# A change to a kernel

A Trainium2 kernel in Tile for eight cores. Each change is traced through the code before it is run; then its result is given, and at the end why.

## The reference

~~~python
import jax, jax.numpy as jnp
from jax import lax
import numpy as np
D_MODEL = 1024
BATCH = 1
SEQ = 1024
DEPTH = 1
GRID_W = 64
D_MIX = D_MODEL
D_CONV = D_MIX // 2
D_ATTN = D_MIX - D_CONV
HEAD_DIM = 64
N_HEADS = D_ATTN // HEAD_DIM
CONV_WIDTH = 31
NA_ROWS = 8
NA_COLS = 16
D_FF = -(-8 * D_MODEL // (3 * 256)) * 256
D_IN = 2 * D_CONV + 3 * D_ATTN
EPS = 1e-6
kernel_name = "hybrid_conformer_conv_neighbourhood_attn_block"
def rms_norm(x, g):
    xf = x.astype(jnp.float32)
    y = xf * lax.rsqrt(jnp.mean(xf * xf, axis=-1, keepdims=True) + EPS)
    return (y * g.astype(jnp.float32)).astype(x.dtype)
def layer_norm(x, g, b):
    xf = x.astype(jnp.float32)
    mu = jnp.mean(xf, axis=-1, keepdims=True)
    xc = xf - mu
    y = xc * lax.rsqrt(jnp.mean(xc * xc, axis=-1, keepdims=True) + EPS)
    return (y * g.astype(jnp.float32) + b.astype(jnp.float32)).astype(x.dtype)
def conformer_conv(a, gate, dw_kernel, dw_bias, ln_g, ln_b):
    u = a * jax.nn.sigmoid(gate)
    pad = CONV_WIDTH // 2
    y = lax.conv_general_dilated(
        u, dw_kernel[:, None, :], window_strides=(1,), padding=[(pad, pad)],
        dimension_numbers=("NWC", "WIO", "NWC"), feature_group_count=u.shape[-1])
    y = y + dw_bias
    y = layer_norm(y, ln_g, ln_b)
    return jax.nn.silu(y)
def neighbourhood_attention(q, k, v, rpb):
    B, S, H, Dh = q.shape
    rows = S // GRID_W
    kh = min(NA_ROWS, rows)
    kw = NA_COLS
    qg = q.reshape(B, rows, GRID_W, H, Dh)
    kg = k.reshape(B, rows, GRID_W, H, Dh)
    vg = v.reshape(B, rows, GRID_W, H, Dh)
    cols = jnp.arange(GRID_W)
    col_start = jnp.clip(cols - kw // 2, 0, GRID_W - kw)
    col_idx = col_start[:, None] + jnp.arange(kw)[None, :]
    col_bias_idx = col_idx - cols[:, None] + (NA_COLS - 1)
    scale = Dh ** -0.5
    def row_block(r):
        row_start = jnp.clip(r - kh // 2, 0, rows - kh)
        q_r = lax.dynamic_index_in_dim(qg, r, axis=1, keepdims=False)
        k_rows = lax.dynamic_slice_in_dim(kg, row_start, kh, axis=1)
        v_rows = lax.dynamic_slice_in_dim(vg, row_start, kh, axis=1)
        k_win = k_rows[:, :, col_idx]
        v_win = v_rows[:, :, col_idx]
        s = jnp.einsum("bqhd,brqchd->bhqrc", q_r, k_win,
                       preferred_element_type=jnp.float32) * scale
        row_bias_idx = row_start + jnp.arange(kh) - r + (NA_ROWS - 1)
        bias = rpb[:, row_bias_idx][:, :, col_bias_idx]
        s = s + jnp.transpose(bias, (0, 2, 1, 3))[None].astype(jnp.float32)
        p = jax.nn.softmax(s, axis=(-2, -1))
        return jnp.einsum("bhqrc,brqchd->bqhd", p.astype(v_win.dtype), v_win)
    out = lax.map(row_block, jnp.arange(rows))
    return jnp.moveaxis(out, 0, 1).reshape(B, S, H * Dh)
def setup_float32(seed: int = 0) -> dict:
    key = jax.random.key(0)
    ks = jax.random.split(key, 16)
    f32 = jnp.float32
    n = lambda k, shape, s: (jax.random.normal(k, shape, f32) * s).astype(f32)
    return {
        "x": n(ks[0], (BATCH, SEQ, D_MODEL), 1.0),
        "norm1_g": 1.0 + n(ks[1], (DEPTH, D_MODEL), 0.02),
        "w_in": n(ks[2], (DEPTH, D_MODEL, D_IN), D_MODEL ** -0.5),
        "q_norm_g": 1.0 + n(ks[3], (DEPTH, HEAD_DIM), 0.02),
        "k_norm_g": 1.0 + n(ks[4], (DEPTH, HEAD_DIM), 0.02),
        "rpb": n(ks[5], (DEPTH, N_HEADS, 2 * NA_ROWS - 1, 2 * NA_COLS - 1), 0.1),
        "dw_kernel": n(ks[6], (DEPTH, CONV_WIDTH, D_CONV), CONV_WIDTH ** -0.5),
        "dw_bias": n(ks[7], (DEPTH, D_CONV), 0.02),
        "conv_ln_g": 1.0 + n(ks[8], (DEPTH, D_CONV), 0.02),
        "conv_ln_b": n(ks[9], (DEPTH, D_CONV), 0.02),
        "w_out": n(ks[10], (DEPTH, D_MIX, D_MODEL), D_MIX ** -0.5),
        "norm2_g": 1.0 + n(ks[11], (DEPTH, D_MODEL), 0.02),
        "w_gate": n(ks[12], (DEPTH, D_MODEL, D_FF), D_MODEL ** -0.5),
        "w_up": n(ks[13], (DEPTH, D_MODEL, D_FF), D_MODEL ** -0.5),
        "w_down": n(ks[14], (DEPTH, D_FF, D_MODEL), D_FF ** -0.5),
    }
def reference_float32(x, norm1_g, w_in, q_norm_g, k_norm_g, rpb, dw_kernel, dw_bias,
              conv_ln_g, conv_ln_b, w_out, norm2_g, w_gate, w_up, w_down):
    B, S, _ = x.shape
    splits = [D_CONV, 2 * D_CONV, 2 * D_CONV + D_ATTN, 2 * D_CONV + 2 * D_ATTN]
    for l in range(DEPTH):
        h = rms_norm(x, norm1_g[l])
        z = h @ w_in[l]
        a, gate, q, k, v = jnp.split(z, splits, axis=-1)
        conv_out = conformer_conv(a, gate, dw_kernel[l], dw_bias[l],
                                  conv_ln_g[l], conv_ln_b[l])
        q = rms_norm(q.reshape(B, S, N_HEADS, HEAD_DIM), q_norm_g[l])
        k = rms_norm(k.reshape(B, S, N_HEADS, HEAD_DIM), k_norm_g[l])
        v = v.reshape(B, S, N_HEADS, HEAD_DIM)
        attn_out = neighbourhood_attention(q, k, v, rpb[l])
        mix = jnp.concatenate([conv_out, attn_out], axis=-1)
        x = x + mix @ w_out[l]
        h = rms_norm(x, norm2_g[l])
        x = x + (jax.nn.silu(h @ w_gate[l]) * (h @ w_up[l])) @ w_down[l]
    return x
_drawn_inputs = setup_float32
def setup_float32(seed=0):
    import zlib
    import numpy as np
    out = dict(_drawn_inputs(seed))
    spreads = {}
    factors = {'norm1_g': 5.151,
     'q_norm_g': 8.0,
     'k_norm_g': 8.0,
     'rpb': 5.783,
     'dw_bias': 11.391,
     'conv_ln_g': 19.796,
     'conv_ln_b': 19.197,
     'norm2_g': 4.093}
    for name, (base, spread) in spreads.items():
        noise = np.random.default_rng([zlib.crc32(name.encode()), seed]).standard_normal(out[name].shape)
        drawn = base * np.exp(spread * noise) if base else spread * noise
        out[name] = __import__('jax').numpy.asarray(drawn.astype(out[name].dtype))
    for name, factor in factors.items():
        out[name] = (out[name] * factor).astype(out[name].dtype)
    return out
def setup_inputs():
    return {k: jnp.asarray(v).astype(jnp.bfloat16) for k, v in setup_float32(0).items()}
def reference(**inputs):
    out = reference_float32(**{k: v.astype(jnp.float32) for k, v in inputs.items()})
    return jax.tree.map(lambda v: v.astype(jnp.bfloat16), out)
~~~

## The kernel

This version passes the check below.

~~~python
import numpy as np
import ml_dtypes
import concourse.bass as bass
from concourse import mybir
from concourse.libnrt import (
    PhysicalAddress,
    get_dma_mask_from_physical,
    logical_to_physical_core_id,
)
G = [list(range(8))]
BF = mybir.dt.bfloat16
F32 = mybir.dt.float32
ACT = mybir.ActivationFunctionType
ALU = mybir.AluOpType
AX = mybir.AxisListType
POOL = mybir.EngineType.Pool
SP = mybir.EngineType.SP
AE = mybir.EngineType.Activation
EPS = 1e-6
NEG = -1e30
def input_shard_spec():
    every = ("core_a", "core_b", "hbm")
    return {
        "rpb": (None, every, None, None),
        "dw_kernel": (None, None, every),
        "dw_bias": (None, every),
        "w_gate": (None, None, "hbm"),
        "w_up": (None, None, "hbm"),
        "w_down": (None, None, "hbm"),
    }
def phys(arm, r):
    lg = arm.logical
    return logical_to_physical_core_id(lg - lg % 8 + r, arm.node_id_4 & 1, trn_type="TRN2")
def route(arm, r):
    dst = phys(arm, r)
    pa = PhysicalAddress.from_phys(dst, node_id=arm.node_id_4)
    return dict(
        pid=pa.pnc,
        routing_id=arm.pa.rid,
        dma_engine_mask=get_dma_mask_from_physical(arm.pa.phys, dst),
    )
def n_inc(arm, src, dst):
    return bin(get_dma_mask_from_physical(phys(arm, src), phys(arm, dst))).count("1")
def bc(ap, dims):
    return bass.AP(tensor=ap.tensor, offset=ap.offset, ap=[list(ap.ap[0])] + [list(d) for d in dims])
def constants():
    ident = np.eye(128, dtype=np.float32)
    p = np.arange(128)
    jbig = (p[:, None] + np.arange(248)[None, :] == 183).astype(np.float32)
    blk = (p[:, None] // 64 == p[None, :] // 64).astype(np.float32)
    i2 = (p[:, None] % 64 == np.arange(64)[None, :]).astype(np.float32)
    qr, qc = p // 8, p % 8
    st = np.clip(qr - 4, 0, 8)
    kr = np.arange(16)
    row = np.where((kr[None] >= st[:, None]) & (kr[None] < st[:, None] + 8), 0.0, NEG)
    u = np.arange(24)
    col = np.where((u[None] >= qc[:, None]) & (u[None] <= qc[:, None] + 15), 0.0, NEG)
    rest = np.concatenate([jbig, blk, i2, row, col], axis=1).astype(np.float32)
    return ident.astype(ml_dtypes.bfloat16), rest.astype(ml_dtypes.bfloat16)
def kernel(tc, ins, outs):
    nc = tc.nc
    x, w_in, out = ins["x"][0], ins["w_in"][0], outs[0][0]
    c_ident, c_rest = constants()
    d_ident = nc.inline_tensor(c_ident, name="c_ident")
    d_rest = nc.inline_tensor(c_rest, name="c_rest")
    with tc.sbuf_pool(name="sb", bufs=1) as sb, tc.psum_pool(name="ps", bufs=4) as psA, \
            tc.psum_pool(name="pt", bufs=2) as psB, tc.psum_pool(name="pa", bufs=2) as psC, \
            tc.sbuf_pool(name="wk", bufs=2) as wk:
        early_cm = tc.sbuf_pool(name="early", bufs=1)
        early = early_cm.__enter__()
        def E(shape, dt, name):
            return early.tile(shape, dt, name=name)
        def T(shape, dt, name):
            return sb.tile(shape, dt, name=name)
        def PA(shape, dt, name):
            return psA.tile(shape, dt, name=name, tag="a")
        def PB(shape, dt, name):
            return psB.tile(shape, dt, name=name, tag="b")
        def PC(shape, dt, name):
            return psC.tile(shape, dt, name=name, tag="c")
        ident = T([128, 128], BF, "ident")
        rest = T([128, 248 + 128 + 64 + 16 + 24], BF, "rest")
        jbig, blk1 = rest[:, 0:248], rest[:, 248:376]
        i2, rowm, colm = rest[:, 376:440], rest[:, 440:456], rest[:, 456:480]
        xt = [E([128, 1024], BF, f"xt{j}") for j in range(8)]
        win = E([128, 8, 5, 64], BF, "win")
        prg = T([8, 128], BF, "prg")
        prm = T([53, 128], BF, "prm")
        f2 = T([128, 24], BF, "f2")
        wo = T([128, 8, 1024], BF, "wo")
        xown = T([128, 1024], BF, "xown")
        wg = T([128, 8, 1408], BF, "wg")
        wu = T([128, 8, 1408], BF, "wu")
        hT = E([128, 8, 1024], BF, "hT")
        mixc = T([128, 4, 128], BF, "mixc")
        mixa = T([128, 4, 128], BF, "mixa")
        x2res = T([128, 2, 512], BF, "x2res")
        h2o = T([128, 8, 128], BF, "h2o")
        h2p = T([128, 8, 128], BF, "h2p")
        rp2 = T([128, 128], F32, "rp2")
        act = T([128, 11, 256], BF, "act")
        actp = T([128, 11, 256], BF, "actp")
        fin = T([128, 8, 1024], BF, "fin")
        ACTP = [(0, 4), (4, 8), (8, 11)]
        with tc.collective(
            replica_groups=G,
            shared_outs=[mixc[:], mixa[:], x2res[:], h2p[:], rp2[:], actp[:], fin[:]],
            sems=11,
        ) as cc:
            s_c, s_a, s_h, s_x, s_r = cc.sems[0:5]
            s_act = cc.sems[5:8]
            s_f = cc.sems[8:11]
            xv = x.rearrange("(r cb c) d -> cb r c d", r=16, cb=8)
            wiv = w_in.rearrange("(k p) (g n) -> p k g n", p=128, g=5)
            def ld(o, i):
                return nc.sync.dma_start(out=o, in_=i)
            def ldw(g):
                ld(win[:, :, g, :], wiv[:, :, g, bass.ds(pid * 64, 64)])
            ld(xt[0][:], xv[0])
            nc.scalar.dma_start(out=ident[:], in_=d_ident[:, :])
            nc.scalar.dma_start(out=prg[:], in_=ins["norm1_g"][0].rearrange("(k p) -> k p", p=128))
            nc.scalar.preload_act_table_set("natural_log_exp_and_others")
            ld(xt[1][:], xv[1])
            pid = nc.sync.partition_id()
            ldw(0)
            ldw(1)
            ld(xt[2][:], xv[2])
            ld(xt[3][:], xv[3])
            ldw(2)
            ldw(3)
            ld(xt[4][:], xv[4])
            ld(xt[5][:], xv[5])
            ld(xt[6][:], xv[6])
            ld(xt[7][:], xv[7])
            ldw(4)
            par = nc.sync.snap(pid % 2)
            opar = nc.sync.snap(1 - par)
            nc.vector.memset(prm[:], 0.0)
            nc.vector.memset(f2[:], 0.0)
            def ldq(o, i):
                return nc.gpsimd.dma_start(out=o, in_=i)
            ldq(rest[:], d_rest[:, :])
            rp = ins["rpb"][0, 0]
            ldq(f2[0:120, :], bass.AP(tensor=rp.tensor, offset=rp.offset, ap=[[31, 15], [1, 8], [1, 24]]))
            for h in range(2):
                ldq(prm[0:1, 64 * h:64 * h + 64], ins["q_norm_g" if h == 0 else "k_norm_g"][:, :])
                ldq(prm[1:2, 64 * h:64 * h + 64], ins["dw_bias"][:, :])
            ldq(prm[2 + 2:2 + 33, 0:64], ins["dw_kernel"][0])
            ldq(prm[2 + 1:2 + 32, 64:128], ins["dw_kernel"][0])
            ldq(prm[36:44, :], ins["norm2_g"][0].rearrange("(k p) -> k p", p=128))
            for i, nm in enumerate(("conv_ln_g", "conv_ln_b")):
                ldq(prm[44 + 4 * i:48 + 4 * i, :], ins[nm][0].rearrange("(r a p) -> a r p", r=8, a=4))
            wov = ins["w_out"][0].rearrange("(h r a p) n -> h a r p n", h=2, r=8, a=4)
            for h in range(2):
                for a in range(4):
                    ld(wo[:, 4 * h + a, :], wov[h, a])
            ld(xown[:], x.rearrange("(p c) d -> c p d", c=8)[bass.ds(pid, 1)].squeeze(0))
            gv = ins["w_gate"][0].rearrange("(k p) n -> p k n", p=128)
            uv = ins["w_up"][0].rearrange("(k p) n -> p k n", p=128)
            FFC = [(0, 256), (256, 640), (640, 1024), (1024, 1408)]
            def ld_ff(c):
                lo, hi = FFC[c]
                ld(wg[:, :, lo:hi], gv[:, :, lo:hi])
                ld(wu[:, :, lo:hi], uv[:, :, lo:hi])
            def ld_ff_after(c):
                lo = FFC[c][0]
                nc.gpsimd.memset(wg[0:1, 0, lo:lo + 2], 0.0)
                nc.gpsimd.memset(wu[0:1, 0, lo:lo + 2], 0.0)
                ld_ff(c)
            ld_ff(0)
            epsb = T([128, 1], F32, "epsb")
            nc.vector.memset(epsb[:], EPS)
            avg = T([128, 128], BF, "avg")
            nc.vector.memset(avg[:], 1.0 / 512)
            ones_v = T([128, 8, 128], BF, "ones_v")
            nc.vector.memset(ones_v[:, :, 64:128], 1.0)
            qT = T([128, 1024], BF, "qT")
            kT = T([128, 1024], BF, "kT")
            nc.vector.memset(qT[64:128, :], 0.0)
            nc.vector.memset(kT[64:128, :], 0.0)
            U = T([128, 528], BF, "U")
            nc.vector.memset(U[:, 0:8], 0.0)
            nc.vector.memset(U[:, 520:528], 0.0)
            gcol = T([128, 8], F32, "gcol")
            pcol = T([128, 53], F32, "pcol")
            ssq = T([128, 8], F32, "ssq")
            lnx = T([128, 8], F32, "lnx")
            rx = T([128, 8], F32, "rx")
            rxb = T([128, 8], BF, "rxb")
            ecol = T([128, 8], BF, "ecol")
            gq = T([128, 1], F32, "gq")
            gk = T([128, 1], F32, "gk")
            M = T([128, 17, 2, 64], BF, "M")
            kp = T([128, 34], BF, "kp")
            bedge = T([128, 3, 128], BF, "bedge")
            bint = T([128, 3, 128], BF, "bint")
            def xtile(j):
                pt = PB([128, 8, 128], BF, f"xT{j}")
                for k in range(8):
                    nc.tensor.transpose(pt[:, k, :], xt[j][:, 128 * k:128 * k + 128], ident[:])
                nc.vector.tensor_copy(out=hT[:, :, 128 * j:128 * j + 128], in_=pt[:])
            def xsq(j):
                sq = wk.tile([128, 1024], BF, name=f"sq{j}", tag="sq", bufs=1)
                nc.scalar.activation(sq[:], xt[j][:], ACT.Square, accum_out=ssq[:, j:j + 1])
            def xgram(j, pg):
                for k in range(8):
                    hs = hT[:, k, 128 * j:128 * j + 128]
                    nc.tensor.matmul(pg[:], lhsT=hs, rhs=hs, start=(k == 0), stop=(k == 7))
            def xdiag(j, pg):
                dg = wk.tile([128, 128], BF, name=f"dg{j}", tag="dg", bufs=1)
                nc.vector.scalar_tensor_tensor(dg[:], pg[:], 1.0, ident[:], ALU.mult, ALU.mult,
                                               accum_out=ssq[:, j:j + 1])
            def stats(h):
                c = slice(4 * h, 4 * h + 4)
                nc.scalar.activation(lnx[:, c], ssq[:, c], ACT.Ln, bias=epsb[:], scale=1.0 / 1024)
                nc.scalar.activation(rx[:, c], lnx[:, c], ACT.Exp, scale=-0.5)
                nc.vector.tensor_scalar(ecol[:, c], ssq[:, c], 64 * EPS / 1024, 64 * EPS * EPS, ALU.mult, ALU.add)
                nc.vector.tensor_copy(out=rxb[:, c], in_=rx[:, c])
            def z_mm(pz, g, h, c0=0, c1=512):
                for k in range(8):
                    nc.tensor.matmul(
                        pz[:, c0:c1], lhsT=win[:, k, g:g + 2, :].rearrange("p a b -> p (a b)"),
                        rhs=hT[:, k, 512 * h + c0:512 * h + c1], start=(k == 0), stop=(k == 7))
            def qk_sq(h, pz):
                sq = wk.tile([128, 512], BF, name=f"qsq{h}", tag="qsq")
                nc.scalar.activation(sq[:], pz[:], ACT.Square)
                return sq
            def qk_ss(h, sq):
                pss = (PA if h == 0 else PB)([128, 512], F32, f"qss{h}")
                nc.tensor.matmul(pss[:], lhsT=blk1, rhs=sq[:], start=True, stop=False)
                for j in range(4):
                    nc.tensor.matmul(pss[:, 128 * j:128 * j + 128], lhsT=bc(ecol[:, 4 * h + j:4 * h + j + 1], [(0, 128)]),
                                     rhs=ident[:], start=False, stop=(j == 3))
                return pss
            def qk_rs(h, pss):
                R = wk.tile([128, 512], F32, name=f"qR{h}", tag="f512", bufs=4)
                nc.scalar.activation(R[:], pss[:], ACT.Ln, scale=1.0 / 64)
                nc.scalar.activation(R[:], R[:], ACT.Exp, scale=-0.5)
                return R
            def qk_ap(h, pz, R):
                sl = slice(512 * h, 512 * h + 512)
                nc.vector.scalar_tensor_tensor(qT[0:64, sl], pz[0:64, :], gq[0:64, :], R[0:64, :], ALU.mult, ALU.mult)
                nc.vector.scalar_tensor_tensor(kT[0:64, sl], pz[64:128, :], gk[64:128, :], R[64:128, :], ALU.mult, ALU.mult)
            def r_bcast(h, defer=False, eng="act"):
                pR = PC([128, 4, 128], F32, f"pR{h}")
                for j in range(4):
                    nc.tensor.matmul(pR[:, j, :], lhsT=bc(rxb[:, 4 * h + j:4 * h + j + 1], [(0, 128)]),
                                     rhs=ident[:], start=True, stop=True)
                def copy():
                    Rs = wk.tile([128, 512], F32, name=f"Rs{h}", tag="f512", bufs=4)
                    if eng == "act":
                        nc.scalar.activation(Rs[:], pR[:].rearrange("p a b -> p (a b)"), ACT.Copy)
                    else:
                        nc.vector.tensor_copy(out=Rs[:], in_=pR[:].rearrange("p a b -> p (a b)"))
                    return Rs
                return copy if defer else copy()
            def ag_pre(h, pz, Rs, defer=False):
                zn = wk.tile([128, 512], F32, name=f"zn{h}", tag="f512", bufs=4)
                nc.vector.tensor_tensor(zn[:], pz[:], Rs[:], ALU.mult)
                e = wk.tile([64, 512], F32, name=f"sg{h}", tag="sg")
                nc.vector.tensor_scalar(e[:], zn[64:128, :], -43.0, None, ALU.max)
                def sig():
                    nc.scalar.activation(e[:], e[:], ACT.Exp, scale=-1.0)
                    nc.scalar.activation(e[:], e[:], ACT.Ln, bias=1.0)
                    nc.scalar.activation(e[:], e[:], ACT.Exp, scale=-1.0)
                if defer:
                    sig.tile = e
                    return zn, sig
                sig()
                return zn, e
            def ag_post(h, zn, e):
                av = zn[0:64, :].rearrange("p (cb r c t) -> p t cb r c", cb=4, r=16, t=2)
                rv = e[:].rearrange("p (cb r c t) -> p t cb r c", cb=4, r=16, t=2)
                for t in range(2):
                    uv_ = U[64 * t:64 * t + 64, 8:520].rearrange("p (r cb c) -> p cb r c", r=16, cb=8)
                    nc.vector.tensor_tensor(uv_[:, 4 * h:4 * h + 4], av[:, t], rv[:, t], ALU.mult)
            def z_v(h):
                pv = PB([128, 4, 64], F32, f"zv{h}")
                for j in range(4):
                    for k in range(8):
                        nc.tensor.matmul(
                            pv[:, j, :], lhsT=hT[:, k, 512 * h + 128 * j:512 * h + 128 * j + 128],
                            rhs=win[:, k, 4, :], start=(k == 0), stop=(k == 7))
                nc.vector.tensor_tensor(ones_v[:, 4 * h:4 * h + 4, 0:64], pv[:],
                                        bc(rx[:, 4 * h:4 * h + 4], [(1, 4), (0, 64)]), ALU.mult)
            srca = T([64, 8, 128], BF, "srca")
            po = [None, None]
            live = {}
            def attn_s(j):
                lo, hi = max(j - 1, 0), min(j + 2, 8)
                n = hi - lo
                s = PA([128, 384], F32, f"s{j}")
                nc.tensor.matmul(s[:, 0:128 * n], lhsT=qT[:, 128 * j:128 * j + 128],
                                 rhs=kT[:, 128 * lo:128 * hi], start=True, stop=True)
                bt = bint[:] if 0 < j < 7 else (bedge[:, 1:3] if j == 0 else bedge[:, 0:2])
                nm = wk.tile([128, 1], F32, name=f"nm{j}", tag="nm", bufs=3)
                sb_ = wk.tile([128, 384], F32, name=f"sb{j}", tag="sbias", bufs=3)
                nc.vector.tensor_tensor_reduce(sb_[:, 0:128 * n], s[:, 0:128 * n], bt.rearrange("p a b -> p (a b)"),
                                               scale=-1.0, scalar=3e38, op0=ALU.add, op1=ALU.min, accum_out=nm[:])
                p = wk.tile([128, 384], BF, name=f"p{j}", tag="p", bufs=3)
                nc.scalar.activation(p[:, 0:128 * n], sb_[:, 0:128 * n], ACT.Exp, bias=nm[:], scale=-1.0)
                live[j] = (p, lo, n)
            def attn_t(j):
                p, lo, n = live[j]
                pt = PB([128, 3, 128], BF, f"pT{j}")
                for b in range(n):
                    nc.tensor.transpose(pt[:, b, :], p[:, 128 * b:128 * b + 128], ident[:])
                ptb = wk.tile([128, 3, 128], BF, name=f"ptb{j}", tag="ptb")
                nc.vector.tensor_copy(out=ptb[:, 0:n], in_=pt[:, 0:n])
                live[j] = (ptb, lo, n)
            def attn_v(j):
                ptb, lo, n = live[j]
                h, i = j // 4, j % 4
                if i == 0:
                    po[h] = PC([128, 4, 128], F32, f"po{h}")
                for b in range(n):
                    nc.tensor.matmul(po[h][:, i, :], lhsT=ones_v[:, lo + b, :], rhs=ptb[:, b, :],
                                     start=(b == 0), stop=(b == n - 1))
            def attn_r(h):
                rc = wk.tile([64, 512], F32, name=f"orc{h}", tag="sg")
                nc.scalar.activation(rc[:], po[h][64:128].rearrange("p a b -> p (a b)"), ACT.Ln)
                nc.scalar.activation(rc[:], rc[:], ACT.Exp, scale=-1.0)
                return rc
            def attn_w(h, rc):
                nc.vector.tensor_tensor(
                    srca[:].rearrange("p c (r b) -> p b r c", b=8)[:, 4 * h:4 * h + 4],
                    po[h][0:64].rearrange("p b (r c) -> p b r c", c=8),
                    rc[:].rearrange("p (b r c) -> p b r c", b=4, c=8), ALU.mult)
            def win_scale(eng, g0, g1):
                for k in range(8):
                    eng.tensor_scalar(win[:, k, g0:g1], win[:, k, g0:g1], gcol[:, k:k + 1], 1.0, ALU.mult, ALU.mult)
            ENG = mybir.EngineType
            with tc.manual_schedule(engines={ENG.PE, ENG.Activation, ENG.DVE, ENG.Pool, ENG.SP}):
                pw = PC([128, 128], F32, "pw")
                def warm(n):
                    for _ in range(n):
                        nc.tensor.matmul(pw[:], lhsT=avg[:], rhs=avg[:], start=True, stop=True)
                warm(22)
                pp = PC([128, 64], BF, "pp")
                xtile(0)
                xsq(0)
                nc.tensor.transpose(pp[:, 56:64], prg[:, :], ident[0:8, 0:8])
                nc.vector.tensor_copy(out=gcol[:], in_=pp[:, 56:64])
                xtile(1)
                xsq(1)
                win_scale(nc.vector, 0, 2)
                warm(14)
                pza0 = PA([128, 512], F32, "zag0")
                z_mm(pza0, 0, 0, 0, 256)
                xtile(2)
                xsq(2)
                xtile(3)
                xsq(3)
                win_scale(nc.gpsimd, 2, 4)
                win_scale(nc.gpsimd, 4, 5)
                stats(0)
                z_mm(pza0, 0, 0, 256, 512)
                Rs0 = r_bcast(0, eng="dve")
                xtile(4)
                xsq(4)
                zn0, e0 = ag_pre(0, pza0, Rs0, defer=True)
                xtile(5)
                xsq(5)
                xsq(6)
                nc.tensor.transpose(pp[:, 0:53], prm[:, :], ident[0:53, 0:53])
                nc.vector.tensor_copy(out=pcol[:], in_=pp[:, 0:53])
                nc.vector.tensor_scalar(gq[:], pcol[:, 0:1], 0.125, None, ALU.mult)
                nc.vector.tensor_copy(out=gk[:], in_=pcol[:, 0:1])
                nc.gpsimd.tensor_copy(out=kp[:], in_=pcol[:, 2:36])
                for t in range(2):
                    kv = kp[:].rearrange("p (d t) -> p d t", t=2)[:, :, 1 - t]
                    nc.gpsimd.tensor_tensor(
                        M[:, :, t, :], bc(i2, [(0, 17), (1, 64)]),
                        bc(kv, [(2, 17), (0, 64)]), ALU.mult)
                pzq0 = PA([128, 512], F32, "zqk0")
                z_mm(pzq0, 2, 0)
                xtile(6)
                xsq(7)
                stats(1)
                e0()
                xtile(7)
                pza1 = PA([128, 512], F32, "zag1")
                z_mm(pza1, 0, 1, 0, 256)
                Rs1 = r_bcast(1, eng="dve")
                z_mm(pza1, 0, 1, 256, 512)
                pb = PC([128, 16, 24], F32, "pb")
                for kr in range(16):
                    nc.tensor.matmul(pb[:, kr, :], lhsT=jbig[:, 120 - 8 * kr:248 - 8 * kr], rhs=f2[:], start=True, stop=True)
                ag_post(0, zn0, e0.tile)
                zn1, e1 = ag_pre(1, pza1, Rs1, defer=True)
                for b in range(3):
                    nc.vector.tensor_tensor(
                        bedge[:, b, :].rearrange("p (r c) -> p r c", r=16),
                        pb[:, :, 8 * b:8 * b + 8], bc(rowm, [(1, 16), (0, 8)]), ALU.add)
                for b in range(3):
                    nc.vector.tensor_tensor(
                        bint[:, b, :].rearrange("p (r c) -> p r c", r=16),
                        bedge[:, b, :].rearrange("p (r c) -> p r c", r=16),
                        bc(colm[:, 8 * b:8 * b + 8], [(0, 16), (1, 8)]), ALU.add)
                sq0 = qk_sq(0, pzq0)
                z_v(0)
                pss0 = qk_ss(0, sq0)
                e1()
                pzq1 = PA([128, 512], F32, "zqk1")
                z_mm(pzq1, 2, 1)
                ag_post(1, zn1, e1.tile)
                qk_ap(0, pzq0, qk_rs(0, pss0))
                sq1 = qk_sq(1, pzq1)
                srcc = T([64, 8, 128], BF, "srcc")
                pcs = [PC([128, 256], F32, "pc0"), None]
                def conv(h, d0, d1):
                    if pcs[h] is None:
                        pcs[h] = PC([128, 256], F32, f"pc{h}")
                    for d in range(d0, d1):
                        nc.tensor.matmul(pcs[h][:], lhsT=M[:, d].rearrange("p a b -> p (a b)"),
                                         rhs=U[:, d + 256 * h:d + 256 * h + 256], start=(d == 0), stop=(d == 16))
                def conv_out(h):
                    for t in range(2):
                        nc.scalar.activation(
                            srcc[:].rearrange("p (c t) m -> p t m c", t=2)[:, t, 64 * h:64 * h + 64],
                            pcs[h][64 * t:64 * t + 64, :].rearrange("p (m c) -> p m c", c=4),
                            ACT.Identity, bias=pcol[64 * t:64 * t + 64, 1:2])
                conv(0, 0, 8)
                pss1 = qk_ss(1, sq1)
                conv(0, 8, 13)
                r1 = qk_rs(1, pss1)
                attn_s(0)
                conv(0, 13, 17)
                attn_s(1)
                qk_ap(1, pzq1, r1)
                conv(1, 0, 5)
                attn_t(0)
                conv_out(0)
                conv(1, 5, 9)
                attn_t(1)
                conv(1, 9, 13)
                attn_s(2)
                conv(1, 13, 17)
                conv_out(1)
                inc = cc.remote_dma_broadcast_einops(
                    mixc[:], srcc[:], remote_sem=s_c, rearrange="R (a p) S t -> S (R p) a t", sizes=dict(a=4, p=16))
                cc.wait_inc(s_c, inc, acquire=[mixc[:]])
                ld_ff_after(1)
                attn_v(0)
                attn_s(3)
                attn_v(1)
                attn_s(4)
                attn_t(2)
                attn_s(5)
                z_v(1)
                attn_v(2)
                attn_t(3)
                early_cm.__exit__(None, None, None)
                late_cm = tc.sbuf_pool(name="late", bufs=1, reuse_waits="tile")
                late = late_cm.__enter__()
                wd = late.tile([128, 22, 512], BF, name="wd")
                dv = ins["w_down"][0].rearrange("(h k p) n -> h p k n", h=2, p=128)
                pm = PA([128, 128], F32, "pm")
                for a in range(4):
                    nc.tensor.matmul(pm[:], lhsT=avg[:], rhs=mixc[:, a, :], start=(a == 0), stop=(a == 3))
                xc = T([128, 4, 128], BF, "xc")
                nc.vector.tensor_tensor(xc[:], mixc[:], bc(pm[:], [(0, 4), (1, 128)]), ALU.subtract)
                xq = T([128, 4, 128], BF, "xq")
                nc.scalar.activation(xq[:], xc[:], ACT.Square)
                xg = T([128, 4, 128], F32, "xg")
                for a in range(4):
                    nc.gpsimd.tensor_scalar(xg[:, a], xc[:, a], pcol[:, 44 + a:45 + a], 1.0, ALU.mult, ALU.mult)
                attn_s(6)
                attn_v(3)
                attn_t(4)
                pvv = PA([128, 2, 128], F32, "pvv")
                def warm2(n):
                    for _ in range(n):
                        nc.tensor.matmul(pvv[:, 1], lhsT=avg[:], rhs=avg[:], start=True, stop=True)
                for a in range(4):
                    nc.tensor.matmul(pvv[:, 0], lhsT=avg[:], rhs=xq[:, a, :], start=(a == 0), stop=(a == 3))
                lnr = T([128, 128], F32, "lnr")
                nc.scalar.activation(lnr[:], pvv[:, 0], ACT.Ln, bias=epsb[:])
                nc.scalar.activation(lnr[:], lnr[:], ACT.Exp, scale=-0.5)
                attn_s(7)
                attn_v(4)
                yc = T([128, 4, 128], F32, "yc")
                ey = T([128, 4, 128], F32, "ey")
                cs = T([128, 4, 128], BF, "cs")
                def ln_y(h):
                    hs = slice(2 * h, 2 * h + 2)
                    nc.vector.tensor_tensor(yc[:, hs], xg[:, hs], bc(lnr[:], [(0, 2), (1, 128)]), ALU.mult)
                    for a in range(2 * h, 2 * h + 2):
                        nc.vector.tensor_scalar(ey[:, a], yc[:, a], pcol[:, 48 + a:49 + a], -43.0, ALU.add, ALU.max)
                def ln_e(h):
                    hs = slice(2 * h, 2 * h + 2)
                    nc.scalar.activation(ey[:, hs], ey[:, hs], ACT.Exp, scale=-1.0)
                    nc.scalar.activation(ey[:, hs], ey[:, hs], ACT.Ln, bias=1.0)
                    nc.scalar.activation(ey[:, hs], ey[:, hs], ACT.Exp, scale=-1.0)
                def ln_c(h):
                    for a in range(2 * h, 2 * h + 2):
                        nc.vector.scalar_tensor_tensor(cs[:, a], yc[:, a], pcol[:, 48 + a:49 + a], ey[:, a],
                                                       ALU.add, ALU.mult)
                attn_t(5)
                warm2(3)
                attn_t(6)
                warm2(3)
                attn_v(5)
                ln_y(0)
                attn_t(7)
                warm2(3)
                attn_v(6)
                warm2(8)
                attn_v(7)
                rc0 = attn_r(0)
                ln_e(0)
                ln_y(1)
                attn_w(0, rc0)
                rc1 = attn_r(1)
                ln_c(0)
                attn_w(1, rc1)
                inc = cc.remote_dma_broadcast_einops(
                    mixa[:], srca[:], remote_sem=s_a, rearrange="R (a p) S t -> S (R p) a t", sizes=dict(a=4, p=16))
                cc.wait_inc(s_a, inc, acquire=[mixa[:]])
                ld_ff_after(2)
                ln_e(1)
                ln_c(1)
                x2 = T([128, 1024], BF, "x2")
                px = [PA([128, 512], F32, f"px{i}") for i in range(2)]
                for i in range(2):
                    nc.tensor.matmul(px[i][:], lhsT=ident[:], rhs=xown[:, 512 * i:512 * i + 512], start=True, stop=False)
                def wout(i, cols):
                    for c in cols:
                        src = cs[:, c, :] if c < 4 else mixa[:, c - 4, :]
                        nc.tensor.matmul(px[i][:], lhsT=src, rhs=wo[:, c, 512 * i:512 * i + 512],
                                         start=False, stop=(c == 3))
                ssq2 = T([128, 2], F32, "ssq2")
                ph = PB([128, 8, 128], BF, "ph")
                def tr(i):
                    for k in range(4 * i, 4 * i + 4):
                        nc.tensor.transpose(ph[:, k, :], x2[:, 128 * k:128 * k + 128], ident[:])
                def h2(i):
                    ks = slice(4 * i, 4 * i + 4)
                    nc.vector.tensor_tensor(h2o[:, ks], ph[:, ks], bc(pcol[:, 36 + 4 * i:40 + 4 * i], [(1, 4), (0, 128)]), ALU.mult)
                def sq2(i):
                    sq = wk.tile([128, 512], BF, name=f"x2sq{i}", tag="qsq")
                    nc.scalar.activation(sq[:], x2[:, 512 * i:512 * i + 512], ACT.Square, accum_out=ssq2[:, i:i + 1])
                pgu = [None] * 11
                def up(b, s, hh, k0=0, k1=8):
                    if pgu[b] is None:
                        pgu[b] = PA([128, 2, 2, 128], F32, f"gu{b}")
                    for w, wt in enumerate((wg, wu)):
                        for k in range(k0, k1):
                            nc.tensor.matmul(pgu[b][:, w, s, :], lhsT=wt[:, k, 128 * b:128 * b + 128],
                                             rhs=hh[:, k, :], start=(k == 0 and (k1 == 8 or w == 0)),
                                             stop=(k == 7 and (k0 == 0 or w == 1)))
                warm2(14)
                wout(0, (0, 1))
                wout(1, (0, 1))
                warm2(4)
                wout(0, (4, 5, 6, 7, 2, 3))
                nc.vector.tensor_copy(out=x2[:, 0:512], in_=px[0][:])
                wout(1, (4, 5, 6, 7))
                tr(0)
                h2(0)
                wout(1, (2, 3))
                nc.scalar.activation(x2[:, 512:1024], px[1][:], ACT.Copy)
                up(0, 0, h2o, 0, 4)
                tr(1)
                h2(1)
                up(1, 0, h2o, 0, 4)
                sq2(0)
                sq2(1)
                ss = T([128, 1], F32, "ss")
                nc.vector.tensor_tensor(ss[:], ssq2[:, 0:1], ssq2[:, 1:2], ALU.add)
                r2l = T([128, 1], F32, "r2l")
                nc.scalar.activation(r2l[:], ss[:], ACT.Ln, bias=epsb[:], scale=1.0 / 1024)
                r2 = T([128, 1], BF, "r2")
                nc.scalar.activation(r2[:], r2l[:], ACT.Exp, scale=-0.5)
                RR = T([128, 256], F32, "RR")
                for arm in tc.SwitchCoreId([POOL], n=128):
                    me = arm.logical % 8
                    p_, o_ = me & 1, me ^ 1
                    cc.remote_dma(h2p[:], h2o[:], remote_sem=s_h, **route(arm, o_))
                    cc.remote_dma(x2res[:, 0, :], x2[:, 512 * p_:512 * p_ + 512], remote_sem=s_x, **route(arm, me))
                    cc.remote_dma(x2res[:, 1, :], x2[:, 512 - 512 * p_:1024 - 512 * p_], remote_sem=s_x, **route(arm, o_))
                cc.wait_inc(s_h, 16, acquire=[h2p[:]])
                cc.wait_inc(s_x, 32, acquire=[x2res[:]])
                up(2, 0, h2o, 0, 4)
                up(0, 0, h2o, 4, 8)
                up(1, 0, h2o, 4, 8)
                up(2, 0, h2o, 4, 8)
                pR2 = PB([128, 128], F32, "pR2")
                nc.tensor.matmul(pR2[:], lhsT=bc(r2[:], [(0, 128)]), rhs=ident[:], start=True, stop=True)
                nc.scalar.activation(RR[:, 0:128], pR2[:], ACT.Copy)
                for arm in tc.SwitchCoreId([POOL], n=128):
                    me = arm.logical % 8
                    cc.remote_dma(rp2[:], RR[:, 0:128], remote_sem=s_r, **route(arm, me ^ 1))
                cc.wait_inc(s_r, 16, acquire=[rp2[:]])
                ld_ff_after(3)
                nc.gpsimd.memset(wd[0:1, 0, 0:2], 0.0)
                nc.gpsimd.memset(wd[0:1, 11, 0:2], 0.0)
                ld(wd[:, 0:11, :], dv[bass.ds(par, 1)].squeeze(0))
                ld(wd[:, 11:22, :], dv[bass.ds(opar, 1)].squeeze(0))
                nc.scalar.preload_act_table_set("silu_and_others")
                up(3, 0, h2o)
                nc.vector.tensor_copy(out=RR[:, 128:256], in_=rp2[:])
                def act_block(b):
                    gr = wk.tile([128, 256], F32, name=f"gr{b}", tag="gr")
                    nc.vector.tensor_tensor(gr[:], pgu[b][:, 0].rearrange("p a b -> p (a b)"), RR[:], ALU.mult)
                    nc.scalar.activation(gr[:], gr[:], ACT.Silu)
                    ur = wk.tile([128, 256], F32, name=f"ur{b}", tag="ur")
                    nc.vector.tensor_tensor(ur[:], pgu[b][:, 1].rearrange("p a b -> p (a b)"), RR[:], ALU.mult)
                    nc.vector.tensor_tensor(act[:, b, :], ur[:], gr[:], ALU.mult)
                for ci, (b0, b1) in enumerate(ACTP):
                    for b in range(b0, b1):
                        if pgu[b] is None:
                            up(b, 0, h2o)
                        up(b, 1, h2p)
                        act_block(b)
                    for arm in tc.SwitchCoreId([POOL], n=128):
                        me = arm.logical % 8
                        cc.remote_dma(actp[:, b0:b1, :], act[:, b0:b1, :], remote_sem=s_act[ci], **route(arm, me ^ 1))
                    cc.wait_inc(s_act[ci], 16, acquire=[actp[:, b0:b1, :]])
                res = T([128, 2, 512], BF, "res")
                ov = out.rearrange("(p j) d -> p j d", j=8)
                for f, (s, c0, c1) in enumerate(((0, 0, 512), (1, 0, 256), (1, 256, 512))):
                    pd = PC([128, c1 - c0], F32, f"pd{f}")
                    for b in range(22):
                        src = act[:, b, 128 * s:128 * s + 128] if b < 11 else actp[:, b - 11, 128 - 128 * s:256 - 128 * s]
                        nc.tensor.matmul(pd[:], lhsT=src, rhs=wd[:, b, c0:c1], start=(b == 0), stop=(b == 21))
                    nc.vector.tensor_tensor(res[:, s, c0:c1], pd[:], x2res[:, s, c0:c1], ALU.add)
                    for arm in tc.SwitchCoreId([POOL, SP], n=128):
                        me = arm.logical % 8
                        o = 512 * (me & 1)
                        if me != 0:
                            cc.remote_dma(fin[:, me ^ s, o + c0:o + c1], res[:, s, c0:c1],
                                          remote_sem=s_f[f], **route(arm, 0))
                        else:
                            nc.sync.dma_start(out=ov[:, s, c0:c1], in_=res[:, s, c0:c1])
                            view = [fin[:, r ^ s, 512 * (r & 1) + c0:512 * (r & 1) + c1] for r in range(1, 8)]
                            cc.wait_inc(s_f[f], sum(n_inc(arm, r, 0) for r in range(1, 8)), acquire=view)
                            for js, cl in ((slice(2 + s, 8, 2), 0), (slice(1 - s, 8, 2), 512)):
                                nc.sync.dma_start(out=ov[:, js, cl + c0:cl + c1], in_=fin[:, js, cl + c0:cl + c1])
            late_cm.__exit__(None, None, None)
~~~

## The check

Each version is built for the chip and then run in the instruction-level simulator with its race detector on. The run must end, and the outputs must be finite and agree with the reference within bounds. A version can fail by a data race, a semaphore race, a deadlock, NaN or inf, wrong values, a read of memory that it has not written, or a refusal by the build. The simulator fills memory that was never written with NaN and refuses most reads of bytes that still belong to an earlier tile. Tile gives a tile its slot at its first write; tiles of one tag take their slots in the order in which the code first writes them, while other ready work may be reordered; a deadlock over slots is found when the kernel is built.

## Change 1, to the kernel above

~~~diff
--- before.py
+++ after.py
@@ -298,13 +298,18 @@
                 nc.vector.tensor_tensor_reduce(sb_[:, 0:128 * n], s[:, 0:128 * n], bt.rearrange("p a b -> p (a b)"),
                                                scale=-1.0, scalar=3e38, op0=ALU.add, op1=ALU.min, accum_out=nm[:])
                 p = wk.tile([128, 384], BF, name=f"p{j}", tag="p", bufs=3)
-                nc.scalar.activation(p[:, 0:128 * n], sb_[:, 0:128 * n], ACT.Exp, bias=nm[:], scale=-1.0)
-                live[j] = (p, lo, n)
+                den = wk.tile([128, 1], F32, name=f"den{j}", tag="den", bufs=3)
+                nc.scalar.activation(p[:, 0:128 * n], sb_[:, 0:128 * n], ACT.Exp, bias=nm[:], scale=-1.0,
+                                     accum_out=den[:])
+                live[j] = (p, lo, n, den)
             def attn_t(j):
-                p, lo, n = live[j]
-                pt = PB([128, 3, 128], BF, f"pT{j}")
+                p, lo, n, den = live[j]
+                nc.vector.reciprocal(den[:], den[:])
+                dg = wk.tile([128, 128], BF, name=f"dg{j}", tag="dg")
+                nc.vector.tensor_scalar(dg[:], ident[:], den[:], None, ALU.mult)
+                pt = PB([128, 3, 128], F32, f"pT{j}")
                 for b in range(n):
-                    nc.tensor.transpose(pt[:, b, :], p[:, 128 * b:128 * b + 128], ident[:])
+                    nc.tensor.matmul(pt[:, b, :], lhsT=p[:, 128 * b:128 * b + 128], rhs=dg[:], start=True, stop=True)
                 ptb = wk.tile([128, 3, 128], BF, name=f"ptb{j}", tag="ptb")
                 nc.vector.tensor_copy(out=ptb[:, 0:n], in_=pt[:, 0:n])
                 live[j] = (ptb, lo, n)
@@ -316,16 +321,11 @@
                 for b in range(n):
                     nc.tensor.matmul(po[h][:, i, :], lhsT=ones_v[:, lo + b, :], rhs=ptb[:, b, :],
                                      start=(b == 0), stop=(b == n - 1))
-            def attn_r(h):
-                rc = wk.tile([64, 512], F32, name=f"orc{h}", tag="sg")
-                nc.scalar.activation(rc[:], po[h][64:128].rearrange("p a b -> p (a b)"), ACT.Ln)
-                nc.scalar.activation(rc[:], rc[:], ACT.Exp, scale=-1.0)
-                return rc
-            def attn_w(h, rc):
-                nc.vector.tensor_tensor(
-                    srca[:].rearrange("p c (r b) -> p b r c", b=8)[:, 4 * h:4 * h + 4],
-                    po[h][0:64].rearrange("p b (r c) -> p b r c", c=8),
-                    rc[:].rearrange("p (b r c) -> p b r c", b=4, c=8), ALU.mult)
+            def attn_w(b0, b1):
+                h, i = b0 // 4, b0 % 4
+                nc.vector.tensor_copy(
+                    out=srca[:].rearrange("p c (r b) -> p b r c", b=8)[:, b0:b1],
+                    in_=po[h][0:64, i:i + b1 - b0].rearrange("p b (r c) -> p b r c", c=8))
             def win_scale(eng, g0, g1):
                 for k in range(8):
                     eng.tensor_scalar(win[:, k, g0:g1], win[:, k, g0:g1], gcol[:, k:k + 1], 1.0, ALU.mult, ALU.mult)
@@ -498,22 +498,21 @@
                                                        ALU.add, ALU.mult)
                 attn_t(5)
                 warm2(3)
+                ln_y(0)
                 attn_t(6)
                 warm2(3)
                 attn_v(5)
-                ln_y(0)
+                ln_e(0)
                 attn_t(7)
                 warm2(3)
                 attn_v(6)
                 warm2(8)
                 attn_v(7)
-                rc0 = attn_r(0)
-                ln_e(0)
+                attn_w(0, 4)
                 ln_y(1)
-                attn_w(0, rc0)
-                rc1 = attn_r(1)
+                ln_e(1)
+                attn_w(4, 8)
                 ln_c(0)
-                attn_w(1, rc1)
                 inc = cc.remote_dma_broadcast_einops(
                     mixa[:], srca[:], remote_sem=s_a, rearrange="R (a p) S t -> S (R p) a t", sizes=dict(a=4, p=16))
                 cc.wait_inc(s_a, inc, acquire=[mixa[:]])
~~~

### Trace

1. The diff, hunk by hunk.
 - `attn_s`: the Exp gains `accum_out=den[:]`. The new tag `den` is [128,1] F32 with bufs=3, and `live[j]` becomes a 4-tuple.
 - `attn_t`: an in-place reciprocal of `den`, then `dg` = ident times `den` (tag `dg`, default bufs=2). `pt` becomes F32, and the transposes become matmuls against `dg`.
 - `attn_r` is removed. `attn_w(b0, b1)` becomes a plain copy from `po` into `srca`.
 - Main sequence: `ln_y(0)` moves ahead of `attn_t(6)`, and `ln_e(0)` moves ahead of `attn_t(7)`. `attn_r` goes away, a call `ln_e(1)` is added after `ln_y(1)`, and the `attn_w` calls become (0,4) and (4,8).

2. Is the row sum right and written before use? `p = exp(-sb_ + nm)` is written by ScalarE, with `den` as its sum along the free dimension over 128·n columns. The accumulator adds the fp32 results, so `den` is the softmax denominator. It covers exactly the columns `attn_t` uses: n=2 for j=0 and j=7, n=3 otherwise. Each `attn_s(j)` comes before `attn_t(j)` in the text, so the reciprocal has a writer under the same name. The maximum element contributes 1, so `den` is not zero and no inf arises.

3. Slots of `den` (3). The order is s0 s1 t0 t1 s2 s3 s4 t2 s5 t3 s6 t4 s7 t5 t6 t7. s3 reuses slot 0, last read in t0; s4 reuses slot 1 after t1. s5 reuses slot 2 after t2, s6 follows t3, and s7 follows t4. Every release is textually earlier than the reuse, as it is for `p`.

4. Slots of `dg` (2). dg2 takes dg0's slot, and its matmul readers in t0 are earlier on PE. Does the name or tag collide with `xdiag`, which asks for tag `dg` with bufs=1? `xdiag` is defined but no printed line calls it; `xsq` fills `ssq`. Only one use of the tag is instantiated.

5. Is the matmul a correct transpose? `lhsT=p[:, 128b:128b+128]` is [128 queries, 128 keys] and `rhs=dg` is [128 queries, 128 queries], so out[key, q] = p[q,key]/den[q]. Both operands are BF. The output is F32 in PSUM, at 3·128·4 = 1536 bytes, under one 2 KiB bank. `start=True` three times in one bank clears has_written bits and not data, as the Trainium skill's PSUM page states, and each block is a single-matmul group. The copy into BF `ptb` reads `pt[:, 0:n]`, which was all written.

6. Operand legality. The `tensor_scalar` takes bf16 `ident` and a [128,1] fp32 pointer scalar, both from partition 0, into SBUF. The reciprocal reads and writes fp32 in place, element by element. The reciprocal and its consumer on VectorE form a same-engine read-after-write, which Tile tracks through the tile `den`.

7. Could the manual order now deadlock? PE in t(j) waits on `dg` from VectorE, which waits on `den` from ScalarE, which waits on sb_ from s(j). For t0, VectorE first has `qk_ap(1)`, whose `r1` comes from ScalarE work issued earlier. For t7, VectorE has `ln_y(0)` and t6 ahead, and both depend on earlier text. Every edge points backward in the program order, so no cycle forms. PB tiles are allocated in the same order as before.

8. The new `attn_w`. For (0,4), h=0 and i=0, so `po[0][0:64, 0:4]` is viewed as p,4,16,8. The destination `srca[..., 0:4]` viewed as p b r c is also 64,4,16,8. For (4,8), h=1 and i=0 with the same shapes. `attn_w(4,8)` follows `attn_v(7)`, and both precede the broadcast of `srca`, so every byte is written. Partitions 64:128 of `po` are still written and are now unread. Since `ptb` already carries 1/den, dropping `rc` leaves the normalisation intact. The `orc` tiles leave tag `sg`, which only reduces pressure.

9. Space: about 512 bytes for `dg` plus under 100 bytes for `den` per partition. This is small growth.

10. The layer-norm moves. `ln_y(0)` reads `xg`, `lnr` and `pcol`; `lnr` is finished before `attn_s(7)`, and `yc`, `ey` are written there first. `ln_e(0)` follows `ln_y(0)` and `ln_c(0)` follows both. This half gives ey = sigmoid(y) and cs = y·sigmoid(y), unchanged.

11. Half 1: does the added `ln_e(1)` replace the old one? The last hunk ends at `cc.wait_inc(s_a, inc, acquire=[mixa[:]])`. Its counts agree: six lines removed and five added, 22 to 21. Past it the kernel still holds `ld_ff_after(2)`, `ln_e(1)`, `ln_c(1)`, and no hunk removes them. So `ln_e(1)` runs twice before `ln_c(1)`.

12. What do two trips do? `ln_e` works in place on `ey[:, 2:4]`: Exp(-ey), Ln(1+·), Exp(-·). The first trip turns y into sigmoid(y). The second reads that and leaves sigmoid(sigmoid(y)), between 0.5 and about 0.731. No `ln_y(1)` runs in between to restore y. `ln_c(1)` then forms y times that value. At y = 20 it gives about 14.6 in place of 20; at y = -20 it gives about -10 in place of almost 0.

13. Is this visible? `conv_ln_g` is scaled by 19.796 and `conv_ln_b` by 19.197 times a 0.02 draw, so |y| is typically near 20. cs[:, 2:4] feeds `wout` columns 2 and 3, which is 256 of the 1024 mixed channels on every core and token. Errors of 5 to 10 there pass through `w_out` (spread 1/32) as shifts of order 3 to 5 in each x2 element, and then through norm2 and the feed-forward. That is well beyond rounding. All the values stay finite: the clamp at -43 bounds the first Exp, and the second trip's arguments lie in [0,1].

14. Does the repeat raise anything sooner? Both calls are ScalarE work on the same tile, ordered by Tile, and `ln_c(1)` follows both, so there is no race. The functions stay Exp and Ln.

15. Weighing. The attention rewrite closes at slots, shapes, banks and order. The one fault is certain on every schedule: the sigmoid is applied twice to half of the convolution channels. The run should end with finite outputs that differ from the reference by far more than rounding.

Verdict before the run: it gives wrong values (chance of passing: 3 in 100).

### Result

The version gave wrong values.

~~~text
AssertionError: relative error 4.672355e-01 > 2e-2
assert 0.46723548833297945 < 0.02
~~~

## Trying a fix

Step 11 found the fault and step 12 its arithmetic. The relative error 4.672355e-01 against 2e-2 fits `ey[:, 2:4]` passing through `ln_e(1)` twice. The added call belongs to the new order; the leftover call after `ld_ff_after(2)` has to go, which keeps the intended move.

~~~diff
--- before.py
+++ after.py
@@ -518,5 +518,4 @@
                 cc.wait_inc(s_a, inc, acquire=[mixa[:]])
                 ld_ff_after(2)
-                ln_e(1)
                 ln_c(1)
                 x2 = T([128, 1024], BF, "x2")
~~~

With one `ln_e(1)` between `ln_y(1)` and `ln_c(1)`, `ey[:, 2:4]` holds the sigmoid once, as half 0 does. No tile, count or space total changes. The remaining risk is a second value error that the large one hid, chiefly in the new attention path, where 1/den is rounded to bf16 in `dg`; that rounding is about 0.2 to 0.4 percent, well under 2e-2. The shapes and the sum cover the same columns, so a pass is likely. Chance of passing: 94 in 100.

The patched version passed the check.

The run confirms that one `ln_e(1)` cures the fault; the patched version was not run on a chip. The new order and the attention rewrite stay whole. Deleting the added call and keeping the older one would also leave one sigmoid, but would give up the earlier place of half 1. The run tested the change's hunks together, so it proves none of them alone.

## Why change 1 failed

The rule comes from the code: `ln_e` rewrites its slice of `ey` in place, so it must run exactly once between the `ln_y` that sets the slice and the `ln_c` that reads it. Before the change, the single call after `ld_ff_after(2)` kept to that. A chip would compute the same wrong product, since the instructions themselves ask for it (not run).

The trace in hindsight. The forecast before the first run was right. Steps 11 and 12 decided it, and their numbers hold when recounted. In step 13 the "order 3 to 5" shift per element of x2 is an estimate that the message does not measure. The patched version keeps the whole attention rewrite, including `dg`, `den` and the F32 `pt`, so its pass agrees with steps 2 to 8 in the simulator, without testing each by itself; it settles nothing there about a chip.

To carry over. When a change moves a call to a helper that updates a tile in place, check in the lines beyond the hunk that the old call is gone, and count how often the helper runs on each slice between the write that resets it and the read that uses it.
